# A change to a kernel

A Trainium2 kernel in Tile. Each change is traced through the code before it is run; then its result is given, and at the end why.

## The inputs

From the reference program:

~~~python
D_MODEL = 1024
BATCH = 1
SEQ = 1024
DEPTH = 1
N_META = 16
D_MIX = D_MODEL
D_ATTN = D_MIX // 2
D_CONV = D_MIX - D_ATTN
ATTN_HEADS = 4
HEAD_DIM = D_ATTN // (2 * ATTN_HEADS)
V_HEAD_DIM = 2 * HEAD_DIM
ROPE_DIM = HEAD_DIM // 4
ROPE_THETA = 500000.0
CONV_WIDTH = 31
D_FF = 4 * D_MODEL
Q_BLOCK = 128
EPS = 1e-6
N_Q_COLS = ATTN_HEADS * 2 * HEAD_DIM
N_K_COLS = ATTN_HEADS * 2 * HEAD_DIM
N_V_COLS = ATTN_HEADS * V_HEAD_DIM
N_C_COLS = 2 * D_CONV
D_IN = N_Q_COLS + N_K_COLS + N_V_COLS + N_C_COLS
kernel_name = "hymba_diffattn_conformer_hybrid"
_drawn_inputs = setup_inputs
def setup_inputs(seed: int = 0) -> dict:
    key = jax.random.key(seed)
    ks = jax.random.split(key, 20)
    f = jnp.float32
    n = lambda k, shape, s: (jax.random.normal(k, shape, f) * s).astype(f)
    return {
        "x": n(ks[0], (BATCH, SEQ, D_MODEL), 1.0),
        "meta_tokens": n(ks[1], (N_META, D_MODEL), 1.0),
        "norm1_gain": 1.0 + n(ks[2], (DEPTH, D_MODEL), 0.02),
        "w_in": n(ks[3], (DEPTH, D_MODEL, D_IN), D_MODEL ** -0.5),
        "q_norm_gain": 1.0 + n(ks[4], (DEPTH, HEAD_DIM), 0.02),
        "k_norm_gain": 1.0 + n(ks[5], (DEPTH, HEAD_DIM), 0.02),
        "lambda_q1": n(ks[6], (DEPTH, HEAD_DIM), 0.1),
        "lambda_k1": n(ks[7], (DEPTH, HEAD_DIM), 0.1),
        "lambda_q2": n(ks[8], (DEPTH, HEAD_DIM), 0.1),
        "lambda_k2": n(ks[9], (DEPTH, HEAD_DIM), 0.1),
        "subln_gain": 1.0 + n(ks[10], (DEPTH, V_HEAD_DIM), 0.02),
        "conv_w": n(ks[11], (DEPTH, CONV_WIDTH, D_CONV), CONV_WIDTH ** -0.5),
        "conv_b": n(ks[12], (DEPTH, D_CONV), 0.02),
        "conv_ln_gain": 1.0 + n(ks[13], (DEPTH, D_CONV), 0.02),
        "conv_ln_bias": n(ks[14], (DEPTH, D_CONV), 0.02),
        "w_out": n(ks[15], (DEPTH, D_MIX, D_MODEL), D_MIX ** -0.5),
        "norm2_gain": 1.0 + n(ks[16], (DEPTH, D_MODEL), 0.02),
        "w_up": n(ks[17], (DEPTH, D_MODEL, D_FF), D_MODEL ** -0.5),
        "w_down": n(ks[18], (DEPTH, D_FF, D_MODEL), D_FF ** -0.5),
    }
def setup_inputs(seed=0):
    import zlib
    import numpy as np
    out = dict(_drawn_inputs(seed))
    spreads = {}
    factors = {'norm1_gain': 2.851,
     'q_norm_gain': 6.126,
     'k_norm_gain': 5.251,
     'lambda_q1': 4.294,
     'lambda_k2': 8.0,
     'subln_gain': 5.054,
     'conv_b': 4.123,
     'conv_ln_gain': 6.486,
     'conv_ln_bias': 7.658,
     'norm2_gain': 3.51}
    for name, (base, spread) in spreads.items():
        noise = np.random.default_rng([zlib.crc32(name.encode()), seed]).standard_normal(out[name].shape)
        drawn = base * np.exp(spread * noise) if base else spread * noise
        out[name] = __import__('jax').numpy.asarray(drawn.astype(out[name].dtype))
    for name, factor in factors.items():
        out[name] = (out[name] * factor).astype(out[name].dtype)
    return out
~~~

## The kernel

This version passes the check below.

~~~python
import math
from contextlib import ExitStack
import concourse.bass as bass
import concourse.tile as tile
from concourse import mybir
from concourse.masks import make_identity
from concourse._compat import with_exitstack
F32 = mybir.dt.float32
F32R = mybir.dt.float32r
BF16 = mybir.dt.bfloat16
AF = mybir.ActivationFunctionType
ALU = mybir.AluOpType
AX = mybir.AxisListType
P = 128
D = 1024
NT = 8
NMETA = 16
NPOS = NMETA + NT * P
NH = 4
HD = 64
TAPS = 31
NF = 4096
EPS = 1e-6
NSLOT = 8
MASKED = -1e30
LATER = -200000
LOOK = 2
UQB = 3
FIN = 3
VPOS = (3,4)
APOSN = (3, 6)
SPOS = (4,6)
VBANK = "ssxxxxxxx"
C0 = -1
W0 = 12
AOUT = (16, 18, 20, 22, 24, 26, 28, 30)
KLAG = 1
YD = (0,4)
LNA = (0,1,2,3,4,5,6,7)
LNS = (0,2)
BLAG = 1
PRI = -150
XPA = (2,)
QG = 3
QDI = 1
WR = 2
W1T = 5
@with_exitstack
def hybrid_layer_kernel(
    ctx: ExitStack,
    tc: tile.TileContext,
    x: bass.AP,
    meta: bass.AP,
    w_in: bass.AP,
    q_gain: bass.AP,
    k_gain: bass.AP,
    lams: bass.AP,
    cols: bass.AP,
    taps: bass.AP,
    rope: bass.AP,
    ngains: bass.AP,
    w_out: bass.AP,
    w_up: bass.AP,
    w_down: bass.AP,
    out: bass.AP,
):
    nc = tc.nc
    V, S, T, G = nc.vector, nc.scalar, nc.tensor, nc.gpsimd
    cp = ctx.enter_context(tc.tile_pool(name="cp", bufs=1))
    sp = ctx.enter_context(tc.tile_pool(name="sp", bufs=3))
    big = ctx.enter_context(tc.tile_pool(name="big", bufs=NSLOT))
    dr = ctx.enter_context(tc.tile_pool(name="dr", bufs=1, space=bass.MemoryType.DRAM))
    trp = ctx.enter_context(tc.tile_pool(name="trp", bufs=2, space=bass.MemoryType.PSUM))
    ps_a = tc.tile_pool(name="ps_a", bufs=6, space=bass.MemoryType.PSUM, reuse_waits="tile")
    pa = ps_a.__enter__()
    def slot(shape, dt, name):
        return big.tile(shape, dt, tag="slot", name=name)
    def tmp(shape, dt, name):
        return sp.tile(shape, dt, tag="tmp", name=name, bufs=4)
    def small(shape, name, bufs=2):
        return sp.tile(shape, F32, tag=name, name=name, bufs=bufs)
    def tr_bank(name):
        return trp.tile([P, 4, P], F32, tag="tr", name=name)
    RS = G
    warm = cp.tile([P, 1], F32, tag="warm", name="warm")
    G.memset(warm, 0.0)
    S.activation(warm, warm, AF.Exp)
    ident = cp.tile([P, P], F32, tag="ident", name="ident")
    make_identity(nc, ident)
    identb = cp.tile([P, P], BF16, tag="identb", name="identb")
    V.tensor_copy(identb, ident)
    maskb = cp.tile([P, P], BF16, tag="maskb", name="maskb")
    G.memset(maskb, 0.0)
    G.affine_select(out=maskb, in_=maskb, compare_op=ALU.is_ge, fill=MASKED, base=0,
                    pattern=[[-1, P]], channel_multiplier=1)
    mhalf = cp.tile([P, 8], F32, tag="mhalf", name="mhalf")
    G.memset(mhalf, -0.5)
    def rsqrt_of(dst, ss, eps):
        parts, n = ss.shape
        ms = small([P, 8], "ms", 4)[:parts, :n]
        RS.tensor_scalar(ms, ss, eps, None, ALU.add)
        G.tensor_tensor(out=dst, in0=ms, in1=mhalf[:parts, :n], op=ALU.pow)
    def split(hi, lo, src, eng=None):
        S.activation(hi, src, AF.Copy)
        (eng or V).tensor_tensor(out=lo, in0=src, in1=hi.bitcast(F32), op=ALU.subtract)
    def load_row(w, src, k, gain=None, eng=None):
        raw = sp.tile([P, 512], F32, tag="raw", name="raw", bufs=4)
        nc.sync.dma_start(raw, src[k * P:(k + 1) * P, :])
        if gain is None:
            split(w[:, 0, k, :], w[:, 1, k, :], raw, eng)
        else:
            g = gain[:, k:k + 1]
            S.activation(w[:, 0, k, :], raw, AF.Identity, scale=g)
            V.scalar_tensor_tensor(w[:, 1, k, :], raw, g, w[:, 0, k, :].bitcast(F32), ALU.mult, ALU.subtract)
    def load_half(src, name, gain=None, pool=None):
        w = (pool or wpool[0]).tile([P, 2, 4, 512], F32R, tag="slot", name=name)
        for k in range(4):
            load_row(w, src, k, gain)
        return w
    def load_in(g, pools=(None, None)):
        return [load_half(w_in[512 * hf:512 * hf + 512, 512 * g:512 * g + 512], f"w{g}{hf}",
                          gains[:, 0, 4 * hf:4 * hf + 4], pools[hf]) for hf in range(2)]
    wpool = [None]
    wp_a = tc.tile_pool(name="wp_a", bufs=2, reuse_waits="tile")
    wpool[0] = wp_a.__enter__()
    yt_pool = tc.tile_pool(name="yt_pool", bufs=1, side="right", reuse_waits="tile")
    ytp = yt_pool.__enter__()
    cv_pool = tc.tile_pool(name="cv_pool", bufs=1, side="right", reuse_waits="tile")
    cvp = cv_pool.__enter__()
    xm = cp.tile([P, 8, 48], F32R, tag="xm", name="xm")
    G.memset(xm.bitcast(F32), 0.0)
    mraw = slot([NMETA, D], F32, "mraw")
    nc.sync.dma_start(mraw, meta)
    xs = [slot([P, 4, D], F32, f"xs{g}") for g in range(2)]
    for t in range(2):
        nc.sync.dma_start(xs[0][:, t, :], x[t * P:(t + 1) * P, :])
    gains = cp.tile([P, 2, 8], F32, tag="gains", name="gains")
    nc.sync.dma_start(gains, ngains)
    xT = []
    for c in range(4):
        xT.append(slot([P, 2, 8, 260], F32R, f"xT{c}"))
    def xcol(t):
        return 4 + P * (t % 2)
    def norm_tile(src, parts, dst, t=-1):
        ss = small([P, 1], "ss")
        junk = sp.tile([P, D], BF16, tag="tmp", name="junk", bufs=4)
        S.activation(junk[:parts, :], src, AF.Square, accum_out=ss[:parts])
        rs = small([P, 1], "rs")
        rsqrt_of(rs[:parts], ss[:parts], D * EPS)
        V.tensor_scalar(src, src, rs[:parts, 0:1], D ** 0.5, ALU.mult, ALU.mult)
        for hf in range(2):
            bank = pa.tile([P, 4, P], F32, tag="mm", name="xtr") if t in XPA else tr_bank("xtr")
            for q in range(4):
                k = hf * 4 + q
                T.transpose(bank[:, q, :parts], src[:, k * P:(k + 1) * P], ident[:parts, :parts])
            dst(hf, bank)
    def meta_dst(hf, bank):
        ks = slice(4 * hf, 4 * hf + 4)
        split(xm[:, ks, 0:NMETA], xm[:, ks, 32:32 + NMETA], bank[:, :, :NMETA])
    norm_tile(mraw, NMETA, meta_dst)
    xmf = xm.bitcast(F32)
    for c in range(4):
        for part in range(2):
            o = 32 * part + 4 * c
            V.tensor_copy(xT[c][:, part, :, 0:4], xmf[:, :, o:o + 4])
    def x_tile(t):
        def tok_dst(hf, bank):
            c0 = xcol(t)
            split(xT[t // 2][:, 0, 4 * hf:4 * hf + 4, c0:c0 + P],
                  xT[t // 2][:, 1, 4 * hf:4 * hf + 4, c0:c0 + P], bank)
        norm_tile(xs[t // 4][:, t % 4, :], P, tok_dst, t)
    x_tile(0)
    x_tile(1)
    wu = [load_in(3)]
    for t in range(2, 8):
        nc.sync.dma_start(xs[t // 4][:, t % 4, :], x[t * P:(t + 1) * P, :])
    for t in range(2, 8):
        x_tile(t)
    cvec = cp.tile([P, 4, 4], F32, tag="cvec", name="cvec")
    nc.sync.dma_start(cvec, cols)
    cw = cvp.tile([P, 4, TAPS], F32, tag="cw", name="cw")
    nc.sync.dma_start(cw, taps)
    V.tensor_scalar(cw, cw, 0.5, None, ALU.mult)
    lnh = cp.tile([P, 2, 4], F32, tag="lnh", name="lnh")
    V.tensor_scalar(lnh[:, 0, :], cvec[:, :, 1], 0.5, None, ALU.mult)
    V.tensor_scalar(lnh[:, 1, :], cvec[:, :, 2], 0.5, None, ALU.mult)
    gsub = cp.tile([P, 1], F32, tag="gsub", name="gsub")
    V.tensor_scalar(gsub, cvec[:, 0, 3:4], (1.0 - 0.2) * P ** 0.5, None, ALU.mult)
    gq = tmp([P, HD], F32, "gq")
    gk = tmp([P, HD], F32, "gk")
    nc.sync.dma_start(gq, q_gain.partition_broadcast(P))
    nc.sync.dma_start(gk, k_gain.partition_broadcast(P))
    rtab = tmp([P, 9, 2, 8], F32, "rtab")
    nc.sync.dma_start(rtab, rope)
    tab_pool = tc.tile_pool(name="tab_pool", bufs=1, side="right", reuse_waits="tile")
    tbp = tab_pool.__enter__()
    qtab = tbp.tile([P, 9, 2, 16], F32, tag="qtab", name="qtab")
    ktab = tbp.tile([P, 9, 2, 16], F32, tag="ktab", name="ktab")
    for tab, g in ((qtab, gq), (ktab, gk)):
        for half in range(2):
            gh = g[:, 8 * half:8 * half + 8].unsqueeze(1).broadcast_to([P, 9, 8])
            V.tensor_tensor(out=tab[:, :, 0, 8 * half:8 * half + 8], in0=rtab[:, :, 0, :], in1=gh, op=ALU.mult)
            V.tensor_tensor(out=tab[:, :, 1, 8 * half:8 * half + 8], in0=rtab[:, :, 1, :], in1=gh, op=ALU.mult)
        V.tensor_scalar(tab[:, :, 1, 8:16], tab[:, :, 1, 8:16], -1.0, None, ALU.mult)
    V.tensor_scalar(qtab, qtab, HD ** 0.5, None, ALU.mult)
    gqk = cp.tile([P, HD], F32, tag="gqk", name="gqk")
    V.memset(gqk, 1.0)
    V.tensor_tensor(out=gqk[:, 16:], in0=gq[:, 16:], in1=gk[:, 16:], op=ALU.mult)
    V.tensor_scalar(gqk[:, 16:], gqk[:, 16:], HD ** 0.5, None, ALU.mult)
    lraw = tmp([P, 4, HD], F32, "lraw")
    nc.sync.dma_start(lraw, lams.partition_broadcast(P))
    lpr = tmp([P, 2, HD], F32, "lpr")
    V.tensor_tensor(out=lpr, in0=lraw[:, 0:2, :], in1=lraw[:, 2:4, :], op=ALU.mult)
    lsum = cp.tile([P, 2], F32, tag="lsum", name="lsum")
    V.tensor_reduce(lsum, lpr, axis=AX.X, op=ALU.add)
    lexp = cp.tile([P, 2], F32, tag="lexp", name="lexp")
    S.activation(lexp, lsum, AF.Exp)
    nlam = cp.tile([P, 1], F32, tag="nlam", name="nlam")
    V.tensor_tensor(out=nlam, in0=lexp[:, 1:2], in1=lexp[:, 0:1], op=ALU.subtract)
    V.tensor_scalar(nlam, nlam, -(0.8 - 0.6 * math.exp(-0.3 * 0)), None, ALU.add)
    NK = NPOS // 2
    KO = NMETA // 2
    csum = cvp.tile([P, 4, 15], F32, tag="csum", name="csum")
    V.tensor_tensor(out=csum, in0=cw[:, :, 30:1:-2], in1=cw[:, :, 29::-2], op=ALU.add)
    cb2 = cvp.tile([P, 4], F32, tag="cb2", name="cb2")
    V.tensor_scalar(cb2, cvec[:, :, 0], 2.0, None, ALU.mult)
    yt = ytp.tile([P, 4, NPOS], F32, tag="yt", name="yt")
    def fir(dst, src, k0, tap, n, bias, ka, kb):
        if bias is None:
            S.activation(dst[:, ka - k0:kb - k0], src[:, ka:kb], AF.Copy, scale=tap(0))
        else:
            S.activation(dst[:, ka - k0:kb - k0], src[:, ka:kb], AF.Identity, bias=bias, scale=tap(0))
        for d in range(1, n):
            lo = max(ka, d)
            o = dst[:, lo - k0:kb - k0]
            V.scalar_tensor_tensor(o, src[:, lo - d:kb - d], tap(d), o, ALU.mult, ALU.add)
    cab = {}
    def conv_taps(j, ka, kb, which):
        hb = yt[:, j, :].rearrange("p (s k) -> p s k", s=2)
        def even(d):
            return cw[:, j, TAPS - 1 - 2 * d:TAPS - 2 * d]
        def odd(d):
            return cw[:, j, TAPS - 2 - 2 * d:TAPS - 1 - 2 * d]
        def both(d):
            return csum[:, j, d:d + 1] if d < 15 else even(d)
        with tc.high_priority(offset=LATER):
            if ka == 0:
                cab[j] = [cvp.tile([P, NK - KO + o], F32, tag=n, name=n) for n, o in (("ca", 0), ("cb", 1), ("cc", 0))]
            ca, cb, cc = cab[j]
            if "a" in which:
                fir(ca, hb[:, 0, :], KO, even, 16, cvec[:, j, 0:1], max(ka, KO), kb)
            if "b" in which:
                fir(cb, hb[:, 1, :], KO - 1, odd, 15, None, max(ka, KO - 1), kb)
            if "c" in which:
                xs_ = cvp.tile([P, NK], F32, tag="cx", name="cx")
                V.tensor_tensor(out=xs_, in0=hb[:, 0, :], in1=hb[:, 1, :], op=ALU.add)
                fir(cc, xs_, KO, both, 16, cb2[:, j:j + 1], KO, NK)
                y = yt[:, j, 0:D].rearrange("p (k s) -> p k s", s=2)
                V.tensor_tensor(out=y[:, :, 0], in0=ca, in1=cb[:, 0:NK - KO], op=ALU.add)
                V.tensor_tensor(out=cc, in0=cc, in1=ca, op=ALU.subtract)
                V.tensor_tensor(out=y[:, :, 1], in0=cc, in1=cb[:, 1:], op=ALU.subtract)
    def three(ps, st, mv, first, last):
        T.matmul(ps, st[0], mv[0], start=first, stop=False)
        T.matmul(ps, st[0], mv[1], start=False, stop=False)
        T.matmul(ps, st[1], mv[0], start=False, stop=last)
    for jp in range(2):
        if jp == 0:
            wu.append(load_in(4, (big, big)))
            wk_ = load_in(1, (big, None))
        w = wu[jp]
        order = [(0, 0), (0, 1)] if jp == 0 else []
        order += [(c, jj) for jj in range(2) for c in range(4) if (c, jj) not in order]
        for c, jj in order:
            pu = []
            for ag in range(2):
                ps = pa.tile([P, 512], F32, tag="mm", name="pu")[:, :260]
                f0 = 256 * jj + P * ag
                for k in range(8):
                    wk = w[k // 4]
                    three(ps, (wk[:, 0, k % 4, f0:f0 + P], wk[:, 1, k % 4, f0:f0 + P]),
                          (xT[c][:, 0, k, :], xT[c][:, 1, k, :]), k == 0, k == 7)
                pu.append(ps)
            th = tmp([P, 260], F32, "th")
            S.activation(th, pu[1], AF.Tanh, scale=0.5)
            for n0, n1, k0 in ((4, 260, KO + P * c), (0, 4, 2 * c)):
                dst = yt[:, 2 * jp + jj, :].rearrange("p (s k) -> p k s", s=2)[:, k0:k0 + (n1 - n0) // 2, :]
                V.scalar_tensor_tensor(dst, th[:, n0:n1].rearrange("p (k s) -> p k s", s=2), 1.0,
                                       pu[0][:, n0:n1].rearrange("p (k s) -> p k s", s=2), ALU.add, ALU.mult)
            j = 2 * jp + jj
            if c == 3:
                conv_taps(j, 0, NK, "abc")
    def proj(w, t, bank=None):
        if bank is None:
            bank = pa.tile([P, 512], F32, tag="mm", name="pq")
        if t is None:
            for k in range(8):
                wk = w[k // 4]
                for part in range(2):
                    T.matmul(bank[:48, :], xm[:, k, :], wk[:, part, k % 4, :],
                             start=k == 0 and part == 0, stop=k == 7 and part == 1)
            both = tmp([P, 512], F32, "pm")[:NMETA, :]
            S.activation(both, bank[32:32 + NMETA, :], AF.Copy)
            V.tensor_tensor(out=both, in0=both, in1=bank[:NMETA, :], op=ALU.add)
            return both
        for k in range(8):
            c0 = xcol(t)
            st = (xT[t // 2][:, 0, k, c0:c0 + P], xT[t // 2][:, 1, k, c0:c0 + P])
            wk = w[k // 4]
            three(bank, st, (wk[:, 0, k % 4, :], wk[:, 1, k % 4, :]), k == 0, k == 7)
        return bank
    def sumsq(ps, n):
        ss = small([P, 8], "ss8")
        for g in range(8):
            junk = sp.tile([P, HD], BF16, tag="junk", name="junk3", bufs=2)
            S.activation(junk[:n], ps[:, g * HD:(g + 1) * HD], AF.Square, accum_out=ss[:n, g:g + 1])
        return ss
    def rope_inplace(v, tab, tt, n):
        m1 = tmp([P, 2, 8, 2, 8], F32, "rot")
        V.tensor_tensor(out=m1[:n].rearrange("p a g h d -> p a g (h d)"),
                        in0=v[:, :, 0:16].unsqueeze(1).broadcast_to([n, 2, 8, 16]),
                        in1=tab[:n, tt].unsqueeze(2).broadcast_to([n, 2, 8, 16]), op=ALU.mult)
        V.tensor_tensor(out=v[:, :, 0:16].rearrange("p g (h d) -> p g h d", h=2),
                        in0=m1[:n, 0], in1=m1[:n, 1, :, ::-1, :], op=ALU.add)
    kst = [slot([P, 4, NPOS], F32R, f"kst{hp}") for hp in range(2)]
    kpend = []
    kn_pool = tc.tile_pool(name="kn_pool", bufs=2, side="right", reuse_waits="tile")
    knp = kn_pool.__enter__()
    def k_front(tt):
        n = NMETA if tt == 0 else P
        ps = proj(wk_, None if tt == 0 else tt - 1)
        ss = sumsq(ps, n)
        rk = small([P, 8], "rk")
        rsqrt_of(rk[:n], ss[:n], HD * EPS)
        kn = knp.tile([P, 512], F32, tag="kn", name="kn", bufs=KLAG + 1)[:n]
        kv = kn.rearrange("p (g d) -> p g d", d=HD)
        V.tensor_tensor(out=kv, in0=ps.rearrange("p (g d) -> p g d", d=HD),
                        in1=rk[:n].unsqueeze(2).broadcast_to([n, 8, HD]), op=ALU.mult)
        rope_inplace(kv, ktab, tt, n)
        return tt, kn
    def k_back(tt, kn):
        n = NMETA if tt == 0 else P
        c0 = 0 if tt == 0 else NMETA + P * (tt - 1)
        for hp in range(2):
            kt = knp.tile([P, 2, 4, HD], F32R, tag="kt", name="kt", bufs=2)[:n]
            src = kn.rearrange("p (a h c d) -> p a h c d", a=2, h=2, c=2)[:, hp]
            split(kt[:, :, 0::3, :], kt[:, :, 1:3, :], src)
            bank = tr_bank("ktr")
            ktf = kt.bitcast(F32).rearrange("p h b d -> p (h b d)")
            for q in range(4):
                T.transpose(bank[:, q, :n], ktf[:, q * P:(q + 1) * P], ident[:n, :n])
            S.activation(kst[hp][:, :, c0:c0 + n], bank[:, :, :n], AF.Copy)
    for tt in range(9 + KLAG):
        if tt < 9:
            kpend.append(k_front(tt))
        if tt >= KLAG:
            k_back(*kpend.pop(0))
    kn_pool.__exit__(None, None, None)
    wq_ = load_in(0, (None, big))
    qs = slot([P, NT, 512], F32, "qs")
    r8 = cp.tile([P, NT, 8], F32, tag="r8", name="r8")
    for t in range(NT):
        ps = proj(wq_, t)
        ss = sumsq(ps, P)
        rsqrt_of(r8[:, t, :], ss, HD * EPS)
        qv = qs[:, t, :].rearrange("p (g d) -> p g d", d=HD)
        V.tensor_tensor(out=qv, in0=ps.rearrange("p (g d) -> p g d", d=HD),
                        in1=gqk.unsqueeze(1).broadcast_to([P, 8, HD]), op=ALU.mult)
        rope_inplace(qv, qtab, t + 1, P)
    wv_ = load_in(2)
    vs, mc = [], []
    ps_a.__exit__(None, None, None)
    tab_pool.__exit__(None, None, None)
    cv_pool.__exit__(None, None, None)
    ps_b = tc.tile_pool(name="ps_b", bufs=2, space=bass.MemoryType.PSUM, reuse_waits="tile")
    pb = ps_b.__enter__()
    st_pool = tc.tile_pool(name="st_pool", bufs=1, side="right", reuse_waits="tile")
    stp = st_pool.__enter__()
    def xbank(name):
        return pb.tile([P, 4, P], F32, tag="x", name=name, bufs=2).rearrange("p a b -> p (a b)")
    def vbank(t):
        if VBANK[t] == "x":
            return xbank("pv")
        return pb.tile([P, 1024], F32, tag="s", name="pv")[:, :512]
    state = {}
    def conv_norm(t):
        cs = slice(t * P, (t + 1) * P)
        if t in LNS:
            bank = pb.tile([P, 8, P], F32, tag="s", name="ctrs")[:, 0:4, :]
        else:
            bank = tr_bank("ctr")
        for j in range(4):
            T.transpose(bank[:, j, :], yt[:, j, cs], ident)
        flat = bank.rearrange("p a b -> p (a b)")
        st6 = small([P, 6], "st6")
        V.bn_stats(st6, flat)
        mv = small([P, 2], "mv")
        V.bn_aggr(mv, st6)
        rs = small([P, 1], "rs")
        rsqrt_of(rs, mv[:, 1:2], EPS)
        if t in LNA:
            nm = small([P, 1], "nm")
            V.scalar_tensor_tensor(nm, mv[:, 0:1], -1.0, rs, ALU.mult, ALU.mult)
            S.activation(yt[:, :, cs], bank, AF.Identity, bias=nm[:, 0:1], scale=rs[:, 0:1])
        else:
            V.tensor_scalar(yt[:, :, cs], bank, mv[:, 0:1], rs[:, 0:1], ALU.subtract, ALU.mult)
    def conv_act(hf, j):
        if j == 0:
            mc.append(slot([P, 2, 4, 512], F32R, f"mc{hf}"))
        bank = tr_bank("ctr2")
        for q in range(4):
            t = 4 * hf + q
            T.transpose(bank[:, q, :], yt[:, j, t * P:(t + 1) * P], ident)
        flat = bank.rearrange("p a b -> p (a b)")
        y = tmp([P, 512], F32, "y")
        if j < YD[hf]:
            V.tensor_scalar(y, flat, lnh[:, 0, j:j + 1], lnh[:, 1, j:j + 1], ALU.mult, ALU.add)
        else:
            S.activation(y, flat, AF.Identity, bias=lnh[:, 1, j:j + 1], scale=lnh[:, 0, j:j + 1])
        th = tmp([P, 512], F32, "th2")
        S.activation(th, y, AF.Tanh)
        V.scalar_tensor_tensor(y, th, 1.0, y, ALU.add, ALU.mult)
        split(mc[hf][:, 0, j, :], mc[hf][:, 1, j, :], y)
    ma = [None, None]
    l0s = small([P, NT, NH], "l0s", bufs=1)
    def qstack(i, h, pool=None):
        qt = sp.tile([P, 384], F32R, tag="raw", name="qt", bufs=4)
        qsrc = qs[:, i, h * P:(h + 1) * P].rearrange("p (c d) -> p c d", c=2)
        qt_dup = qt[:, 0:256].rearrange("p (c b d) -> p c b d", c=2, b=2)
        qt_lo = qt[:, 256:384].rearrange("p (c d) -> p c d", c=2)
        qdup = qsrc.unsqueeze(2).broadcast_to([P, 2, 2, HD])
        if i > QDI:
            S.activation(qt_dup, qdup, AF.Copy)
        else:
            V.tensor_copy(qt_dup, qdup)
        (G if i <= QG else V).tensor_tensor(out=qt_lo, in0=qsrc, in1=qt_dup[:, :, 0, :].bitcast(F32), op=ALU.subtract)
        qtf = qt.bitcast(F32)
        bank = pb.tile([P, 4, P], F32, tag="x", name="qtr", bufs=2)
        for q in range(3):
            T.transpose(bank[:, q, :], qtf[:, q * P:(q + 1) * P], ident)
        uq = pool.tile([P, 3, P], F32R, tag=f"uq{h}", name=f"uq{h}") if pool else ap.tile([P, 3, P], F32R, tag="uq", name="uq", bufs=UQB)
        S.activation(uq, bank[:, 0:3, :], AF.Copy)
        return uq, bank
    def scores(i, h, uq, bank, pool=None):
        nkeys = NMETA + P * (i + 1)
        n = 4 * (7 - i) + h
        if n < 2:
            pt = pool.tile([P, 2, NPOS], F32, tag=f"pt{n}", name=f"pt{n}")
        elif n % 3 == 2:
            pt = ap.tile([P, 2, NPOS], F32, tag="pt", name="pt", bufs=1)
        else:
            pt = late_pools["pt"].tile([P, 2, NPOS], F32, tag="pt", name="pt", bufs=2)
        l1 = small([P, 1], "l1", 4)
        lead = NMETA if nkeys > 1024 else 0
        nmain = nkeys - lead
        def score(ps, c, k0, k1):
            kt = kst[h // 2][:, 2 * (h % 2) + c, :]
            rows = slice(64 * c, 64 * c + 64)
            diag = k1 == nkeys
            T.matmul(ps, uq[:, c, :], kt[:, k0:k1], start=True, stop=False)
            T.matmul(ps, uq[rows, 2, :], kt[rows, k0:k1], start=False, stop=not diag)
            if diag:
                T.matmul(ps[:, k1 - k0 - P:k1 - k0], identb, maskb, start=False, stop=True)
        if nkeys <= 512:
            sps = pb.tile([P, 2, 512], F32, tag="s", name="sps")[:, :, :nkeys]
            for c in range(2):
                score(sps[:, c, :], c, 0, nkeys)
            mx = small([P, 2], "mx2", 4)
            V.tensor_reduce(mx, sps, axis=AX.X, op=ALU.max)
            bias = small([P, 2], "bias2", 4)
            V.scalar_tensor_tensor(bias, mx, -1.0, r8[:, i, 2 * h:2 * h + 2], ALU.mult, ALU.mult)
            for c in range(2):
                S.activation(pt[:, c, 0:nkeys], sps[:, c, :], AF.Exp, bias=bias[:, c:c + 1],
                             scale=r8[:, i, 2 * h + c:2 * h + c + 1],
                             accum_out=l0s[:, i, h:h + 1] if c == 0 else l1)
            return pt, l1
        for c in range(2):
            g = 2 * h + c
            lsum_ = l0s[:, i, h:h + 1] if c == 0 else l1
            if lead:
                msp = bank[:, 3, lead * c:lead * c + lead]
                score(msp, c, 0, lead)
                msb = small([P, NMETA], "msb", 4)
                V.tensor_copy(msb, msp)
                mxm = small([P, 1], "mxm", 4)
                V.tensor_reduce(mxm, msb, axis=AX.X, op=ALU.max)
            sps = pb.tile([P, 1024], F32, tag="s", name="sps")
            if nmain <= 512:
                base = 0
                score(sps[:, 0:nmain], c, lead, nkeys)
            else:
                hfw = nmain // 2
                base = 512 - hfw
                score(sps[:, base:512], c, lead, lead + hfw)
                score(sps[:, 512:512 + hfw], c, lead + hfw, nkeys)
            smain = sps[:, base:base + nmain]
            mx = small([P, 1], "mx", 4)
            bias = small([P, 1], "bias", 4)
            V.tensor_reduce(mx, smain, axis=AX.X, op=ALU.max)
            if lead:
                V.tensor_tensor(out=mx, in0=mx, in1=mxm, op=ALU.max)
            V.scalar_tensor_tensor(bias, mx, -1.0, r8[:, i, g:g + 1], ALU.mult, ALU.mult)
            S.activation(pt[:, c, lead:nkeys], smain, AF.Exp, bias=bias[:, 0:1], scale=r8[:, i, g:g + 1],
                         accum_out=lsum_)
            if lead:
                le = small([P, 1], "le")
                S.activation(pt[:, c, 0:lead], msb, AF.Exp, bias=bias[:, 0:1], scale=r8[:, i, g:g + 1],
                             accum_out=le)
                V.tensor_tensor(out=lsum_, in0=lsum_, in1=le, op=ALU.add)
        return pt, l1
    def mix(i, h, pt, l1):
        nkeys = NMETA + P * (i + 1)
        rc = small([P, 1], "rc")
        V.reciprocal(rc, l1)
        V.scalar_tensor_tensor(rc, l0s[:, i, h:h + 1], nlam[:, 0:1], rc, ALU.mult, ALU.mult)
        a = pt[:, 0, 0:nkeys]
        V.scalar_tensor_tensor(a, pt[:, 1, 0:nkeys], rc[:, 0:1], a, ALU.mult, ALU.add)
        u = ap.tile([P, 2, 9, P], F32R, tag="u", name="u")
        merged = (i + 2) % 4 != 1
        groups = [list(range(b, min(b + 4, i + 2))) for b in range(0 if merged else 1, i + 2, 4)]
        for grp in groups if merged else [[0]] + groups:
            bank = tr_bank("atr")
            n = P if merged or grp[0] else NMETA
            for q, b in enumerate(grp):
                k0 = NMETA + P * (b - 1) if b else 0
                T.transpose(bank[:n, q, :], a[:, k0:k0 + n], ident)
            b0, b1 = grp[0], grp[-1] + 1
            split(u[:n, 0, b0:b1, :], u[:n, 1, b0:b1, :], bank[:n, :b1 - b0, :])
        return u
    def values(i, h, u):
        if h == 0:
            state["osb"] = tmp([P, NH, P], F32, "osb")
            state["oss"] = small([P, NH], "oss")
        osb, oss = state["osb"], state["oss"]
        ops = pb.tile([P, 4, P], F32, tag="x", name="ops", bufs=2).rearrange("p a b -> p (a b)")[:, :256]
        for b in range(i + 2):
            n = P if b else NMETA
            vb = (vs[(b - 1) // 4][:, (b - 1) % 4] if b else vm)[:, h]
            T.matmul(ops, u[:n, 0, b, :], vb.rearrange("p a e -> p (a e)"), start=b == 0, stop=False)
            T.matmul(ops[:, 0:P], u[:n, 1, b, :], vb[:, 0, :], start=False, stop=b == i + 1)
        ob = ap.tile([P, P], F32, tag="ob", name="ob")
        S.activation(ob, ops[:, P:2 * P], AF.Copy)
        V.tensor_tensor(out=osb[:, h, :], in0=ops[:, 0:P], in1=ob, op=ALU.add)
        S.activation(ob, osb[:, h, :], AF.Square, accum_out=oss[:, h:h + 1])
    def finish(i, osb, oss):
        if i % 4 == 3:
            ma[i // 4] = (aux if i == 7 else big).tile([P, 2, NH, 512], F32R, tag="slot", name=f"ma{i // 4}")
        r0 = small([P, NH], "r0")
        V.reciprocal(r0, l0s[:, i, :])
        V.tensor_tensor(out=oss, in0=oss, in1=r0, op=ALU.mult)
        V.tensor_tensor(out=oss, in0=oss, in1=r0, op=ALU.mult)
        sr = small([P, NH], "sr")
        rsqrt_of(sr, oss, P * EPS)
        V.tensor_tensor(out=sr, in0=sr, in1=r0, op=ALU.mult)
        V.tensor_tensor(out=osb, in0=osb, in1=sr.unsqueeze(2).broadcast_to([P, NH, P]), op=ALU.mult)
        bank = tr_bank("otr")
        for h in range(NH):
            T.transpose(bank[:, h, :], osb[:, h, :], ident)
        mt = ma[i // 4]
        cs = slice((i % 4) * P, (i % 4) * P + P)
        S.activation(mt[:, 0, :, cs], bank, AF.Identity, scale=gsub[:, 0:1])
        V.scalar_tensor_tensor(mt[:, 1, :, cs], bank, gsub[:, 0:1], mt[:, 0, :, cs].bitcast(F32),
                               ALU.mult, ALU.subtract)
    def wout(e, nh, rows):
        if 0 in rows:
            state[e, nh] = big.tile([P, 2, 4, 512], F32R, tag="slot", name=f"wo{e}{nh}")
        for k in rows:
            load_row(state[e, nh], w_out[512 * e:512 * e + 512, 512 * nh:512 * nh + 512], k,
                     eng=G)
    def half_out(pool, m, w, t):
        if pool is pb:
            ps = pb.tile([P, 4, P], F32, tag="x", name="po", bufs=2).rearrange("p a b -> p (a b)")
        else:
            ps = pool.tile([P, 512], F32, tag="mm", name="po")
        cs = slice((t % 4) * P, (t % 4) * P + P)
        src = m[t // 4]
        for e in range(4):
            three(ps, (src[:, 0, e, cs], src[:, 1, e, cs]), (w[:, 0, e, :], w[:, 1, e, :]), e == 0, e == 3)
        return ps
    cvo = {}
    def conv_out(t, nh):
        if t == 0 and (1, nh) not in state:
            wout(1, nh, range(4))
        ps = half_out(pb, mc, state[1, nh], t)
        xr = sp.tile([P, 512], F32, tag="raw", name="xr", bufs=4)
        nc.sync.dma_start(xr, x[t * P:(t + 1) * P, 512 * nh:512 * nh + 512])
        st = tmp([P, 512], F32, "cvo")
        V.tensor_tensor(out=st, in0=xr, in1=ps, op=ALU.add)
        cvo[t, nh] = dr.tile([P, 512], F32, tag=f"cvo{t}{nh}", name=f"cvo{t}{nh}")
        nc.sync.dma_start(cvo[t, nh], st)
    h2 = [None, None]
    def attn_out(pool, t, nh):
        if t % 4 == 3 and nh == 0:
            h2[t // 4] = big.tile([P, 4, D], F32, tag="slot", name=f"h2{t // 4}")
        hs = h2[t // 4][:, t % 4, 512 * nh:512 * nh + 512]
        nc.sync.dma_start(hs, cvo[t, nh])
        ps = half_out(pool, ma, state[0, nh], t)
        V.tensor_tensor(out=hs, in0=hs, in1=ps, op=ALU.add)
    uqs, pend = [], []
    for t in range(NT):
        ps = proj(wv_, t, vbank(t))
        if t % 4 == 0:
            vs.append(slot([P, 4, NH, 2, P], F32R, f"vs{t // 4}"))
        dst = vs[t // 4][:, t % 4]
        pv = ps.rearrange("p (h e) -> p h e", h=NH)
        split(dst[:, :, 0, :], dst[:, :, 1, :], pv)
        if t == W1T:
            wout(1, 0, range(4))
        for hf in range(2):
            if t == VPOS[hf]:
                for tt in range(4 * hf, 4 * hf + 4):
                    conv_norm(tt)
            if t == APOSN[hf]:
                for j in range(4):
                    conv_act(hf, j)
        for h in range(2):
            if t == SPOS[h]:
                uqs.append(qstack(7, h, stp))
                pend.append(scores(7, h, *uqs.pop(0), stp))
    psm = proj(wv_, None, vbank(NT))
    wp_a.__exit__(None, None, None)
    at_pool = tc.tile_pool(name="at_pool", bufs=2, reuse_waits="tile")
    ap = at_pool.__enter__()
    vm = ap.tile([NMETA, NH, 2, P], F32R, tag="vm", name="vm", bufs=1)
    split(vm[:, :, 0, :], vm[:, :, 1, :], psm.rearrange("p (h e) -> p h e", h=NH))
    units = [(i, h) for i in reversed(range(NT)) for h in range(NH)]
    fill_at = {}
    for k, (t, nh) in enumerate([(t, nh) for nh in range(2) for t in range(NT)]):
        fill_at.setdefault(C0 + k, []).append((conv_out, t, nh))
    for k in range(8):
        fill_at.setdefault(W0 + k // WR, []).append((wout, 0, k // 4, [k % 4]))
    for k, n in enumerate(AOUT):
        fill_at.setdefault(n, []).append((attn_out, pb, 7 - k // 2, k % 2))
    mixed, done, aux = [], [], None
    late_pools = {}
    def ahead(n):
        for m in [n + LOOK + 1] if n else [2, 3]:
            if m < len(units):
                uqs.append(qstack(*units[m]))
        if n + LOOK < len(units):
            pend.append(scores(*units[n + LOOK], *uqs.pop(0)))
    for h in range(2):
        if SPOS[h] >= NT:
            uqs.append(qstack(7, h, stp))
            pend.append(scores(7, h, *uqs.pop(0), stp))
    for n in range(-1, len(units) + BLAG):
        if n < 0:
            with tc.high_priority(offset=PRI):
                for f, *a in fill_at.get(n, []):
                    f(*a)
            continue
        if n != 1:
            ahead(n)
        if n == 0 and APOSN[1] >= NT:
            for j in range(4):
                conv_act(1, j)
        if n < len(units):
            mixed.append(mix(*units[n], *pend.pop(0)))
        if n == 1:
            st_pool.__exit__(None, None, None)
            yt_pool.__exit__(None, None, None)
            aux = ctx.enter_context(tc.tile_pool(name="aux", bufs=1, side="right", reuse_waits="tile"))
            ap2 = tc.tile_pool(name="ap2", bufs=2, reuse_waits="tile")
            late_pools["pt"] = ap2.__enter__()
            ahead(1)
        if n >= BLAG:
            i, h = units[n - BLAG]
            values(i, h, mixed.pop(0))
            if h == NH - 1:
                done.append((n + FIN, i, state["osb"], state["oss"]))
            if done and (n >= done[0][0] or n - BLAG == len(units) - 1):
                finish(*done.pop(0)[1:])
        with tc.high_priority(offset=PRI):
            for f, *a in fill_at.get(n, []):
                f(*a)
    ap2.__exit__(None, None, None)
    at_pool.__exit__(None, None, None)
    ps_b.__exit__(None, None, None)
    wpool[0] = ctx.enter_context(tc.tile_pool(name="wp_b", bufs=3, reuse_waits="tile"))
    pcm = ctx.enter_context(tc.tile_pool(name="ps_c", bufs=6, space=bass.MemoryType.PSUM, reuse_waits="tile"))
    hn = [None, None]
    def norm2(t):
        hv = h2[t // 4][:, t % 4, :]
        cs = slice((t % 4) * P, (t % 4) * P + P)
        if t % 4 == 3:
            hn[t // 4] = [slot([P, 2, 4, 512], F32R, f"hn{t // 4}{kf}") for kf in range(2)]
        ss = small([P, 1], "ss")
        junk = sp.tile([P, D], BF16, tag="tmp", name="junk2", bufs=4)
        S.activation(junk, hv, AF.Square, accum_out=ss)
        rs = small([P, 1], "rs")
        rsqrt_of(rs, ss, D * EPS)
        for kf in range(2):
            xn = tmp([P, 512], F32, "xn")
            V.tensor_scalar(xn, hv[:, 512 * kf:512 * kf + 512], rs[:, 0:1], D ** 0.5, ALU.mult, ALU.mult)
            bank = tr_bank("htr")
            for q in range(4):
                T.transpose(bank[:, q, :], xn[:, q * P:(q + 1) * P], ident)
            dst = hn[t // 4][kf]
            split(dst[:, 0, :, cs], dst[:, 1, :, cs], bank)
    late = [(7 - k // 2, k % 2) for k in range(len(AOUT), 16)]
    for t in (7, 6, 5, 4):
        norm2(t)
        for _ in range(2):
            if late and t < 7:
                attn_out(pcm, *late.pop(0))
    for a in late:
        attn_out(pcm, *a)
    for t in (3, 2, 1, 0):
        norm2(t)
    NB = NF // 512
    def load_up(b):
        return [load_half(w_up[512 * hf:512 * hf + 512, 512 * b:512 * b + 512], f"wup{hf}",
                          gains[:, 1, 4 * hf:4 * hf + 4]) for hf in range(2)]
    def load_down(b):
        return [load_half(w_down[512 * b:512 * b + 512, 512 * nh:512 * nh + 512], f"wdn{nh}",
                          pool=big) for nh in range(2)]
    wup = load_up(0)
    wdn = load_down(0)
    for b in range(NB):
        at = [None, None]
        for c in (1, 0):
            dst = (wpool[0] if c else aux).tile([P, 2, 4, 512], F32R, tag="slot", name=f"at{c}")
            at[c] = dst
            for f in range(4):
                ps = pcm.tile([P, 512], F32, tag="mm", name="pf")
                for k in range(8):
                    w = wup[k // 4]
                    mv = hn[c][k // 4]
                    three(ps, (w[:, 0, k % 4, f * P:(f + 1) * P], w[:, 1, k % 4, f * P:(f + 1) * P]),
                          (mv[:, 0, k % 4, :], mv[:, 1, k % 4, :]), k == 0, k == 7)
                r = tmp([P, 512], F32, "r")
                S.activation(r, ps, AF.Relu)
                V.tensor_tensor(out=r, in0=r, in1=r, op=ALU.mult)
                split(dst[:, 0, f, :], dst[:, 1, f, :], r)
        if b + 1 < NB:
            wup = load_up(b + 1)
        nwdn = load_down(b + 1) if b + 1 < NB else None
        for t in reversed(range(NT)):
            hv = h2[t // 4][:, t % 4, :]
            src = at[t // 4]
            cs = slice((t % 4) * P, (t % 4) * P + P)
            for nh in range(2):
                ps = pcm.tile([P, 512], F32, tag="mm", name="pd")
                for f in range(4):
                    three(ps, (src[:, 0, f, cs], src[:, 1, f, cs]), (wdn[nh][:, 0, f, :], wdn[nh][:, 1, f, :]),
                          f == 0, f == 3)
                hs = hv[:, 512 * nh:512 * nh + 512]
                V.tensor_tensor(out=hs, in0=hs, in1=ps, op=ALU.add)
                if b == NB - 1:
                    nc.sync.dma_start(out[t * P:(t + 1) * P, 512 * nh:512 * nh + 512], hs)
        wdn = nwdn
def kernel(**inputs):
    import numpy as np
    import concourse.bacc as bacc
    from concourse.bass_utils import run_bass_kernel_spmd
    f = {k: np.asarray(v) for k, v in inputs.items()}
    w_in = f["w_in"][0]
    pos = np.arange(NPOS, dtype=np.float32)
    inv = np.float32(500000.0) ** (-np.arange(0, 16, 2, dtype=np.float32) / np.float32(16))
    ang = pos[:, None] * inv[None, :].astype(np.float32)
    tab = np.stack([np.cos(ang), np.sin(ang)], axis=1).astype(np.float32)
    rope = np.zeros((P, 9, 2, 8), np.float32)
    rope[:NMETA, 0] = tab[:NMETA]
    rope[:, 1:] = tab[NMETA:].reshape(NT, P, 2, 8).transpose(1, 0, 2, 3)
    wu = w_in[:, 1536:].reshape(D, 2, 4, P).transpose(0, 2, 1, 3).reshape(D, 1024)
    w_all = np.concatenate([w_in[:, :1536], wu], axis=1)
    ngains = np.stack([f["norm1_gain"][0].reshape(8, P).T, f["norm2_gain"][0].reshape(8, P).T], axis=1)
    cols = np.zeros((P, 4, 4), np.float32)
    for n, name in enumerate(("conv_b", "conv_ln_gain", "conv_ln_bias")):
        cols[:, :, n] = f[name][0].reshape(4, P).T
    cols[:, 0, 3] = f["subln_gain"][0]
    taps = f["conv_w"][0].reshape(TAPS, 4, P).transpose(2, 1, 0)
    arrs = [
        ("x", f["x"][0]),
        ("meta", f["meta_tokens"]),
        ("w_in", w_all),
        ("q_gain", f["q_norm_gain"][0]),
        ("k_gain", f["k_norm_gain"][0]),
        ("lams", np.stack([f["lambda_q1"][0], f["lambda_q2"][0], f["lambda_k1"][0], f["lambda_k2"][0]])),
        ("cols", cols),
        ("taps", taps),
        ("rope", rope),
        ("ngains", ngains),
        ("w_out", f["w_out"][0]),
        ("w_up", f["w_up"][0]),
        ("w_down", f["w_down"][0]),
    ]
    nc = bacc.Bacc("TRN2", target_bir_lowering=False, num_devices=1, dynamic_dma_scratch_size=512)
    arrays, args = {}, []
    for name, a in arrs:
        a = np.ascontiguousarray(a)
        arrays[f"in_{name}"] = a
        args.append(nc.dram_tensor(f"in_{name}", a.shape, mybir.dt.from_np(a.dtype), kind="ExternalInput").ap())
    args.append(nc.dram_tensor("out_0", (NT * P, D), F32, kind="ExternalOutput").ap())
    with tile.TileContext(nc, schedule_with_timeline_sim=True) as tc:
        hybrid_layer_kernel(tc, *args)
    r = run_bass_kernel_spmd(nc, [arrays], core_ids=[0])
    return r.results[0]["out_0"].reshape(1, NT * P, D)
~~~

## The check

Each version is built for the chip and then run in the instruction-level simulator with its race detector on. The run must end, and the outputs must be finite and agree with the reference within bounds. A version can fail by a data race, a semaphore race, a deadlock, NaN or inf, wrong values, a read of memory that it has not written, or a refusal by the build. The simulator fills memory that was never written with NaN and refuses most reads of bytes that still belong to an earlier tile. Tile gives a tile its slot at its first write; tiles of one tag take their slots in the order in which the code first writes them, while other ready work may be reordered; a deadlock over slots is found when the kernel is built. The race detector takes semaphore waits and drains, with what follows from them, as order. Queue order serves between TensorE's matmuls and transposes, except in the row-tile case below; on another engine it does not order a compute instruction's write after an earlier compute instruction's read, whatever the distance. It also counts as data races, when nothing orders them, two engines on one PSUM bank and 32-partition quadrant, reads included; two matmuls from different row tiles of one tiling mode into one bank and quadrant; and two Pool instructions in which different Q7 cores both read or both write the same 16 partitions, the cores being counted from each operand's start partition. A wait on an engine's compute instruction covers its earlier compute instructions. Most reads of SBUF or PSUM bytes last written under another tensor's name are refused, padding included.

## Change 1, to the kernel above

~~~diff
--- before.py
+++ after.py
@@ -44,7 +44,7 @@
 QG = 3
 QDI = 1
 WR = 2
-W1T = 5
+W1T = 4
 @with_exitstack
 def hybrid_layer_kernel(
     ctx: ExitStack,
~~~

### Trace

1. The one hunk changes `W1T` from 5 to 4. Its only use is `if t == W1T: wout(1, 0, range(4))` in the V-projection loop. It moves the tile `wo10` (pool `big`, tag `slot`, `NSLOT = 8`, [P,2,4,512] F32R) and four `raw` tiles (tag `raw`, bufs 4) one trip earlier. With them move four DMAs, four ScalarE copies and four GpSimd subtracts. No PSUM bank, shape or index changes.

2. Values. `load_row` fills `raw` from `w_out[512:1024, 0:512]`, then `split(w[:, 0, k, :], w[:, 1, k, :], raw, eng)` writes both halves for k = 0..3. The first reader is `half_out(pb, mc, state[1, nh], t)` in `conv_out(0, 0)` at n = -1, after the loop. `(1, 0) in state` holds there under either value, so one load happens and every byte is written first. The GpSimd operands `raw` and `w` are in SBUF, which is legal.

3. First-write order of `big`/`slot`: mraw, xs0, the xT0..3 writes from `xmf`, xs1, w40, w41, w10, kst0, kst1, w01, qs. In the V loop: vs0 (t=0), mc0 (t=3, `APOSN[0]`), vs1 (t=4), wo10 (t=5 before, t=4 now, after the vs1 split), mc1 (t=6). The sequence vs1, wo10, mc1 is identical. Between the new and old positions lie `conv_norm(4..7)`, `qstack(7,0,stp)`, `scores(7,0)` and `proj(wv_, 5)`; none allocates from `big`.

4. Is there a slot for wo10? Live tiles in the V loop: xT0..3, kst0, kst1, qs make 7. w01 is last read by the Q projection, so vs0 takes the eighth slot. mc0 needs xT0 released; its last readers are `proj(wv_, 0)` and `proj(wv_, 1)` through `xT[t // 2]`. vs1 needs xT1, free after t=3. wo10 needs xT2, read by t=4 and t=5. mc1 needs xT3, free after t=7. kst, qs, vs0 and mc0 are all read later in attention. So at the new position wo10's first write, the ScalarE copy `S.activation(hi, src, AF.Copy)`, must wait for `proj(wv_, 5)`, which the code writes later.

5. Does `proj(wv_, 5)` depend on wo10? Its operands are xT2 and `wv_` (pool `wp_a`), both complete. Its bank: `VBANK = "ssxxxxxxx"`, so t=0,1 use tag `s` and t=2..8 use tag `x`, bufs 2. The order of tag `x` is pv2, pv3, pv4, qtr (qstack at `SPOS[0] = 4`), pv5, pv6, qtr, pv7. pv5 needs pv4 or qtr released. pv4 is released by `split(dst[:, :, 0, :], dst[:, :, 1, :], pv)` into vs1, which needs only xT1's slot. But pv5 is first written after qtr, so qtr's transposes must come first, and they read `qt`.

6. Who gives `qt` a slot? `qt = sp.tile([P, 384], F32R, tag="raw", name="qt", bufs=4)` shares the tag with `load_row`'s `raw`. Order before the change: raws of `load_in(2)`, qt(7,0) at t=4, four wout raws at t=5, qt(7,1) at t=6. There qt(7,0) came first, was consumed by its transposes, pv5 ran, xT2 was released and wo10 got its slot. Order now: raws of `load_in(2)`, wout raw0..raw3, then qt(7,0), because the `W1T` block stands above the `SPOS` block in the same trip.

7. Run it. The eight `load_in(2)` raws are released once `wv_` is split. `nc.sync.dma_start(raw, ...)` for k = 0,1,2,3 takes all 4 slots. Each raw is released only after its `split`, which writes wo10. qt(7,0) is the fifth tile in order and needs one of them released. The chain closes:
- qt needs a `raw` slot, which needs a write into wo10;
- wo10 needs a `big` slot, which needs xT2 released by `proj(wv_, 5)`;
- `proj(wv_, 5)` writes pv5, ordered after qtr in tag `x`;
- qtr's `T.transpose(bank[:, q, :], qtf[...], ident)` reads qt.

8. Can another release break it? xT3 needs `proj(wv_, 6)` and `proj(wv_, 7)`, whose banks pv6 and pv7 follow qtr in tag `x` too. kst is read by `scores(7,0)`, which needs `uq` from qtr. qs is read by qstack itself. vs0, vs1 and mc0 are read by `values` and `half_out`, downstream of the same chain. All 8 slots (xT2, xT3, kst0, kst1, qs, vs0, mc0, vs1) stay held, so reordering ready work frees none.

9. Does the similar case of mc1 matter? mc1 at t=6 waits on xT3, holding `tmp` tiles and `tr` banks. That block is not moved. Its own wait follows wo10 in tag order and stalls behind it, adding no earlier fault.

10. Weighing. Operands, data and space are sound by steps 2 and 3, and no access is left unordered. The slot cycle raw → wo10 → xT2 → pv5 → qtr → qt → raw follows from per-tag first-write order, so it holds on every schedule. It should be reported as a deadlock when the kernel is built, before any simulation.

Verdict before the run: it deadlocks (chance of passing: 6 in 100).

### Result

The version deadlocked.

~~~text
DeadlockException: Deadlock detected!
Tile qt_2987 (needed by I-2988, InstActivation from kernel.py::432) is waiting for a slot of tag 'raw' of pool 'sp' (bufs=4); all of that tag's slots are held by raw_2907, raw_2911, raw_2915, raw_2919.
Tile wo10_2906 (needed by I-2909, InstActivation from kernel.py::104) is waiting for a slot of tag 'slot' of pool 'big' (bufs=8); all of that tag's slots are held by kst0_1562, kst1_1563, mc0_2829, qs_2218, vs0_2681, vs1_2903, xT2_110, xT3_111.
Tile th2_3138 (needed by I-3139, InstActivation from kernel.py::420) is waiting for a slot of tag 'tmp' of pool 'sp' (bufs=4); all of that tag's slots are held by y_3100, y_3112, y_3124, y_3136.
If the tiles on a line above must be live at the same time, raise bufs= for their tag or give some of them another tag.
  line 794, in kernel: with tile.TileContext(nc, schedule_with_timeline_sim=True) as tc:
~~~

## Trying a fix

Step 7 found it: raw_2907, raw_2911, raw_2915 and raw_2919 starve qt_2987, while wo10_2906 waits for xT2_110 among eight held slots. The th2_3138 line, four y tiles held, is the follow-on stall of step 9. The repair must put qt(7,0) before the four raws.

~~~diff
--- before.py
+++ after.py
@@ -604,6 +604,4 @@
         pv = ps.rearrange("p (h e) -> p h e", h=NH)
         split(dst[:, :, 0, :], dst[:, :, 1, :], pv)
-        if t == W1T:
-            wout(1, 0, range(4))
         for hf in range(2):
             if t == VPOS[hf]:
@@ -617,4 +615,6 @@
                 uqs.append(qstack(7, h, stp))
                 pend.append(scores(7, h, *uqs.pop(0), stp))
+        if t == W1T:
+            wout(1, 0, range(4))
     psm = proj(wv_, None, vbank(NT))
     wp_a.__exit__(None, None, None)
~~~

`W1T = 4` stays. qt(7,0) now precedes the four wout raws, so qtr, pv5 and `proj(wv_, 5)` proceed and release xT2 for wo10. Tags `raw`, `slot`, `x` and `tmp` regain the first-write order of the passing kernel, with qt(7,1) still after the raws. No tile or byte is added. The remaining risk is a different schedule, because wout still precedes `proj(wv_, 5)` in the code, and that weighs little. Chance of passing: 94 in 100.

The patched version passed the check.

The run confirms that moving the `W1T` block below the `SPOS` block cures the slot cycle with `W1T = 4` kept; the patched version was not run on a chip. The load gives up its place ahead of `conv_norm(4..7)` and unit (7,0), and still waits for `proj(wv_, 5)`. "The repair must put qt(7,0) before the four raws" is too strong: a fifth `raw` buffer would also break the cycle, though no run tested its space.

## Why change 1 failed

The deciding rule is the check's: tiles of one tag are first written in the order in which the code writes them, so staging tiles that hold all slots of their tag while they wait for their destination hold back the later tiles of that tag. Before the change, `qt` of unit (7,0) stood ahead of the `wout` loads in tag `raw` and depended on nothing that waited for `wo10`. The loads could then wait for xT2 without harm.

On a chip. The build stops while the instructions are being ordered, so no program exists and nothing reaches a chip.

The trace in hindsight. Steps 6 and 7 decided it, and the eight holders in step 8 match the message exactly. Step 9 is wrong in one detail: the wait for mc1 holds `tmp` tiles but not `tr` banks, since each `ctr2` bank is read only by the instruction that writes its `y`, and the message shows all four `y` tiles already in their slots. The patched version leaves the order of `wo10` and mc1 as it was and passes, which agrees with step 9 that mc1 adds no fault of its own.

To carry over. When a constant moves a staged load earlier, list the first-write order of the staging tag as well as the destination tag. If the staging tiles fill all `bufs` while the destination waits for a slot, check whether the release of that slot depends on a later tile of the staging tag.
